# A change to a kernel

A Trainium2 kernel in raw Bass. Each change is traced through the code before it is run; then its result is given, and at the end why.

## The inputs

From the reference program:

~~~python
D_MODEL = 1024
BATCH = 1
SEQ = 256
DEPTH = 2
HEAD_DIM = 64
N_HEADS = D_MODEL // HEAD_DIM
N_MIXERS = 4
GROUP_HEADS = N_HEADS // N_MIXERS
GROUP_WIDTH = GROUP_HEADS * HEAD_DIM
D_FF = 4 * D_MODEL
NORM_EPS = 1e-6
Q_BLOCK = 128
NEG_INF = -1e30
FORCE = 1e30
TINY = 1e-30
N_BUCKETS = 32
MAX_DISTANCE = 128
N_BIAS_HEADS = 3 * GROUP_HEADS
MOBA_BLOCK = 256
MOBA_TOPK = 3
MOBA_Q_CHUNK = 64
NSA_KV_DIM = HEAD_DIM
CMP_LEN = 32
CMP_STRIDE = 16
CMP_HIDDEN = 256
SLC_LEN = 64
SLC_TOPN = 4
WINDOW = 512
DIFF_HALF = HEAD_DIM // 2
SPLIT_SIZES = ((GROUP_WIDTH,) * 3
               + (GROUP_WIDTH,) * 3
               + (GROUP_WIDTH,)
               + (NSA_KV_DIM,) * 6
               + (3 * GROUP_HEADS,)
               + (GROUP_WIDTH,) * 3)
D_IN = sum(SPLIT_SIZES)
GRID_W = 64
CTX_LEN = 256
N_MIXERS_2 = 3
CHUNK = 64
EPS = 1e-6
ALPHA = (2 * DEPTH) ** 0.25
BETA = (8 * DEPTH) ** -0.25
M_INNER = 2 * D_MODEL
M_HEADS = 4
M_DV = M_INNER // M_HEADS
M_DQK = M_DV // 2
def setup_inputs(seed=0):
    out = dict(first_inputs(seed))
    for name, value in second_inputs(seed + 1).items():
        if name != "x":
            out[name + "_2"] = value
    return out
def setup_inputs(seed=0):
    import zlib
    import numpy as np
    out = dict(_drawn_inputs(seed))
    spreads = {}
    factors = {'cmp_pos_k': 8.0,
     'cmp_pos_v': 3.117,
     'diff_lambda': 3.555,
     'ada_b_2': 5.054,
     'ffn_conv_b_2': 8.0,
     'm_conv_b_2': 8.0,
     'm_w_gates_2': 3.162,
     'm_norm_g_2': 8.0,
     'a_w_dq_2': 8.0,
     'a_q_norm_2': 8.0,
     'a_w_uq_2': 8.0,
     'a_w_dkv_2': 3.552,
     'a_kv_norm_2': 8.0,
     'a_w_out_2': 3.721}
    for name, (base, spread) in spreads.items():
        noise = np.random.default_rng([zlib.crc32(name.encode()), seed]).standard_normal(out[name].shape)
        drawn = base * np.exp(spread * noise) if base else spread * noise
        out[name] = jnp.asarray(drawn.astype(out[name].dtype))
    for name, factor in factors.items():
        out[name] = (out[name] * factor).astype(out[name].dtype)
    return out
~~~

## The kernel

This version passes the check below. Parts that the changes do not touch are left out, as marked.

~~~python
import math
from contextlib import ExitStack
import numpy as np
import concourse.bass as bass
from concourse import mybir
P = 128
F32 = mybir.dt.float32
ALU = mybir.AluOpType
ACT = mybir.ActivationFunctionType
AX = mybir.AxisListType.X
D = 1024
KD = D // P
# ... lines 13 to 22 left out
BANKS = 8
# ... lines 24 to 31 left out
ALPHA = (2 * DEPTH) ** 0.25
# ... lines 33 to 35 left out
MK = 16
# ... lines 37 to 43 left out
    def add(self, name, count=1):
        self.at[name] = self.n
        self.n += count
# ... lines 47 to 52 left out
    def add(self, name, count=1):
        if self.held is not None:
            assert count == 1
            if self.n % BANKS == self.at[self.held] % BANKS:
                self.n += 1
                self.skipped[self.held] += 1
        super().add(name, count)
# ... lines 60 to 83 left out
UNITS = units()
NU = len(UNITS)
# ... lines 86 to 99 left out
def params_layout():
    p = Plan()
    p.add("cond", 16)
    for l in range(DEPTH):
        p.add(("g_attn", l), KD)
        p.add(("g_mlp", l), KD)
        p.add(("subln", l), 1)
# ... lines 107 to 152 left out
        g.w0, g.s0, g.q0 = self.n, len(self.split), self.q
# ... lines 154 to 168 left out
def stream_plan():
    w = Stream()
    for l in range(DEPTH):
        for i in range(2):
            w.group(("proj", l, i), 8, KD, T, "x", pair=True, gain=("g_attn", l))
        w.group(("nat", l), 4, KD, T, "x", natural=True, gain=("g_attn", l))
# ... lines 175 to 201 left out
def ticket_plan():
# ... lines 203 to 205 left out
    for l in range(DEPTH):
        n.add(("proj", l, 0), 4)
# ... lines 208 to 210 left out
        n.add(("proj", l, 1), 4)
        n.add(("nat", l), 4)
        n.add(("hid", l))
        n.add(("hidT", l))
        for i in range(NU + 3):
# ... lines 216 to 218 left out
            if i < NU:
# ... lines 220 to 224 left out
            if i in (ADA_B + 1, ADA_W + 1):
                n.add(("adaT", l, i // ADA_B - 1))
            if l == 0 and i in CTX_AT:
# ... lines 228 to 239 stand in the diff
        for i in range(1, 4):
            n.add(("up", l, i), 4)
        n.add(("down", l), 4)
# ... lines 243 to 297 left out
N = ticket_plan()
def W(name, i=0):
    return ST.w[name] + i
def G(*name):
    return ST.g[name if len(name) > 1 else name[0]]
# ... lines 303 to 308 left out
def build(nc, tokens, stream, side, params, params1, consts, onehot, out, scratch):
    with ExitStack() as ctx:
# ... lines 311 to 325 left out
        bank_full = [sem(f"bank_full{i}") for i in range(BANKS)]
        bank_free = [sem(f"bank_free{i}") for i in range(BANKS)]
# ... lines 328 to 344 left out
        def par_at(name, i=0, n=1):
            return par[:, PAR(name, i):PAR(name, i) + n]
# ... lines 347 to 351 left out
        for name, n in (("qk", 16 * T), ("x2", 2 * T), ("x3", 512), ("vn", 6 * T), ("vsw", 280), ("mixed", KD * T),
                        ("act", 32 * T), ("bias", 12 * 384), ("cbias", 128), ("hid", 64), ("hrow", 4 * 128), ("hidg", 64), ("lamp", 64), ("kc", 32), ("vc", 64),
                        ("s", 3 * 384), ("t", 4 * 384), ("pt", 2 * 384), ("st", 8 * NU), ("lam", 64),
# ... lines 355 to 366 left out
        hid = region(o("hid"), (4, 16))
        hidg = region(o("hidg"), (4, 16))
        hrow = region(o("hrow"), (4, 128))[0:16]
        lamp = region(o("lamp"), (64,))
# ... lines 371 to 375 left out
        st = region(o("st"), (NU, 8))
        lam = region(o("lam"), (64,))
# ... lines 378 to 457 left out
        dve_own, act_own = sem("dve_own"), sem("act_own")
# ... lines 459 to 479 left out
        gate_exp = sem("gate_exp_ready")
        pair_ready, pool_own = sem("head_squares_added"), sem("pool_own")
        cond_exp = sem("condition_exp_ready")
        gelu_arg = sem("gelu_argument_ready")
        gelu_exp = sem("gelu_exp_ready")
        lam_sum = sem("lambda_sums_ready")
        lam_exp = sem("lambda_exp_ready")
        out_copied = sem("out_copied")
        def ps(n, lo=0, hi=512):
            return bank[n % BANKS][:, lo:hi]
# ... lines 490 to 503 left out
        x_from = {("proj", 0, 0): "xT", ("up", 0, 0): ("out", 0), ("proj", 1, 0): ("down", 0), ("up", 1, 0): ("out", 1)}
# ... lines 505 to 508 left out
        def scaled_by(a):
            return a[:, 0:1, 0:T].to_broadcast([P, 2, T])
# ... lines 511 to 520 left out
        def _(sp):
# ... lines 522 to 553 left out
            def load_side(l, j):
                if j < SIDE + CMP_W:
                    n = N(("rms", 2 * l)) if j < SIDE else N(("hid", l))
# ... lines 557 to 565 left out
            for l in range(DEPTH):
                first = ST.w[("proj", l, 0)] + (4 if l else 6)
# ... lines 568 to 585 left out
        def _(pe):
# ... lines 587 to 594 left out
            def linear(g, first=0, end=None):
                N0 = N(g.name)
                for k in range(first, g.K if end is None else end):
                    w, j, q = g.w0 + k // g.kc, k % g.kc, g.q0 + k
                    if j == 0:
                        pe.wait_ge(slot_done, w + 1)
                    pe.wait_ge(x_done, q + 1)
                    cols = SLOT // g.kc
                    a = [ws[:, (g.s0 + k // g.kc) % 2, i, j * cols:(j + 1) * cols] for i in range(2)]
                    x = [split_x(q, i) for i in range(2)]
                    for p in range(g.tickets):
                        n, c = place(g, p)
                        if k == 0 and c == 0:
                            if n >= BANKS:
                                pe.wait_ge(bank_free[n % BANKS], n // BANKS)
                        for i, (wi, xi) in enumerate(((0, 0), (0, 1), (1, 0))):
                            first, last = k == i == c == 0, k == g.K - 1 and i == 2 and (c > 0 or not g.pair)
                            if not g.natural:
                                ins = mm(ps(n, c, c + g.T), a[wi][:, p * P:(p + 1) * P], x[xi], start=first, stop=last)
                            else:
                                nh = g.tickets // (g.T // P)
                                width = 396 if nh == 2 and g.T == T and p % 2 else 512
                                ins = mm(ps(n, 0, width), x[xi][:, (p // nh) * P:(p // nh + 1) * P],
                                         a[wi][:, (p % nh) * 512:(p % nh) * 512 + width], start=first, stop=last)
                        if k == g.K - 1:
                            if c or not g.pair:
                                ins.then_inc(bank_full[n % BANKS], 1)
                        elif p == g.tickets - 1:
                            ins.then_inc(chunk_done, 1)
            def summed_tail(g, i, lo):
# ... lines 625 to 661 left out
                for j, name in enumerate(("mean", "var")):
                    n = N((name, i))
                    pe.wait_ge(bank_free[n % BANKS], n // BANKS)
                    mm(ps(n, 0, g.T), con[:, CON("sums") + j:CON("sums") + j + 1].to_broadcast([P, P]), psum[:, 0:g.T],
                       start=True, stop=True).then_inc(bank_full[n % BANKS], 1)
            def summed_linear(name, i, lo):
                g = G(*name)
                linear(g, 0, g.K - 2)
# ... lines 670 to 694 left out
            keep_warm(N(("proj", 0, 0)), T, T, 3)
# ... lines 696 to 699 left out
            keep_warm(N(("proj", 0, 0)), T, T, 5)
# ... lines 701 to 709 left out
            def spread_sum(i):
# ... lines 711 to 714 left out
                mm(ps(n, 0, T), con[:, CON("sums") + 2:CON("sums") + 3].to_broadcast([P, P]), relu[:, 1, 0:T],
                   start=True, stop=True).then_inc(bank_full[n % BANKS], 1)
            for l in range(DEPTH):
                linear(G("proj", l, 0), 0, 3)
                group_sums(2 * l)
                linear(G("proj", l, 0), 3, 4)
                spread_sum(2 * l)
                linear(G("proj", l, 0), 4, 6)
# ... lines 723 to 728 left out
                linear(G("proj", l, 0), 6)
                if l == 0:
                    pe.wait_ge(dma_con, 16)
                linear(G("proj", l, 1))
                linear(G("nat", l), 0, 6)
                pe.wait_ge(dma_con, 16)
                pe.wait_ge(x3_ready, seen(x3_ready))
                n = N(("hid", l))
# ... lines 737 to 744 left out
                linear(G("nat", l), 6)
                n = N(("hidT", l))
                if n >= BANKS:
                    pe.wait_ge(bank_free[n % BANKS], n // BANKS)
                pe.wait_ge(bank_free[N(("hid", l)) % BANKS], N(("hid", l)) // BANKS + 1)
# ... lines 750 to 756 stand in the diff
                        pe.wait_ge(hid_ready, seen(hid_ready))
                        n = N(("kc", l))
                        if n >= BANKS:
                            pe.wait_ge(bank_free[n % BANKS], n // BANKS)
                        for j in range(2):
                            ins = mm(ps(n, 0, 16), par1_at(("w2k", l), 128 * j, 128), hidg[:, j, :],
# ... lines 763 to 767 left out
                        for j in range(2):
                            ins = mm(bank[n % BANKS][0:16, 0:64], hidg[:, 2 + j, :],
                                     par1_at(("w2v", l), 64 * j, 64), start=(j == 0), stop=(j == 1))
                        ins.then_inc(bank_full[n % BANKS], 1)
                    if i < NU and UNITS[i]["kind"] == "cmp":
                        for n in (N(("kc", l)), N(("vc", l))):
                            pe.wait_ge(bank_free[n % BANKS], n // BANKS + 1)
                    if i < NU:
# ... lines 776 to 825 left out
                    if 0 <= i - 2 < NU:
# ... lines 827 to 833 left out
                            for t in range(2):
                                ins = nc.tensor.transpose(bank[n % BANKS][0:16, t * P:(t + 1) * P],
                                                          s[:, 16 * t:16 * t + 16], ident)
                        else:
# ... lines 838 to 843 stand in the diff
                        if u["first"]:
                            if n >= BANKS:
                                pe.wait_ge(bank_free[n % BANKS], n // BANKS)
                        pe.wait_ge(bank_free[N(("PT", l, j)) % BANKS], N(("PT", l, j)) // BANKS + 1)
# ... lines 848 to 851 left out
                        else:
                            if u["v"][0] == "vn":
                                v = [vn[:, u["v"][1], t, 64 * u["h"]:64 * u["h"] + 64] for t in range(2)]
                            else:
                                v0 = 0 if u["kind"] == "slc" else 64
                                v = [vsw[:, t, v0:v0 + 64] for t in range(2)]
                            mm(ob[:, 0:256], v[0], pt[:, 0:256], start=u["first"], stop=False)
# ... lines 859 to 870 stand in the diff
                spread_sum(2 * l + 1)
                seen(rstd_ready, 2)
                linear(G("up", l, 0), 4)
                for i in range(1, 4):
                    linear(G("up", l, i))
                linear(G("down", l))
# ... lines 877 to 880 left out
            for i in range(4):
                linear(G("m_up", i))
# ... lines 883 to 892 left out
            linear(G("m_v", 0))
# ... lines 894 to 900 left out
            for h in range(1, MH):
                linear(G("m_v", h))
            pe.wait_ge(bank_free[N("m_aT") % BANKS], N("m_aT") // BANKS + 1)
            for h in range(MH):
                for z in range(2):
# ... lines 906 to 909 left out
                    mm(ps(n), ident[f, r:r + 1].to_broadcast([32, P]), rows[f, 0, :], start=True, stop=True).then_inc(bank_full[n % BANKS], 1)
                linear(G("m_qk", h), 0, 4)
# ... lines 912 to 917 left out
                linear(G("m_qk", h), 4)
# ... lines 919 to 928 left out
                linear(G("m_og", h), 0, 3)
# ... lines 930 to 938 left out
                linear(G("m_og", h), 3, 5)
                pe.wait_ge(rden_ready, seen(rden_ready))
                for z in range(2):
# ... lines 942 to 945 left out
                    mm(ps(n), ident[f, r:r + 1].to_broadcast([32, P]), rows[f, 2, :], start=True, stop=True).then_inc(bank_full[n % BANKS], 1)
                linear(G("m_og", h), 5)
# ... lines 948 to 961 left out
            def ffn(l):
                for i in range((NFF // 2, 6)[l]):
                    linear(G("ffn_in", l, i))
# ... lines 965 to 968 left out
            linear(G("a_dkv"))
            linear(G("a_dq"))
# ... lines 971 to 974 left out
            linear(G("a_ukv"))
            linear(G("a_v"))
            for i in range(2):
                linear(G("a_uq", i))
# ... lines 979 to 1029 left out
        def _(act_):
# ... lines 1031 to 1049 left out
            def feed_to(q_):
                while fed["q"] <= q_:
                    q = fed["q"]
                    g, k, _, _, before = ST.chunks[q]
                    s_ = g.s0 + k // g.kc
                    weights_to(s_)
                    if g.src == "ffa":
                        act_.wait_ge(ffa_ready, NFF * g.name[1] + k + 1)
                    elif g.fresh is not None:
                        act_.wait_ge(h_ready, KD * g.fresh + k + 1)
                    elif g.name in x_from:
                        n = N(x_from[g.name]) + k // 2
                        act_.wait_ge(bank_free[n % BANKS], n // BANKS + 1)
                    elif g.src == "act":
                        act_.wait_ge(act_ready, 16 * g.name[1] + k // 2 + 1)
                    if before is not None:
                        act_.wait_ge(*chunk_end(before))
                    if g.gain:
                        do(split_x(q, 0), source(g, k), ACT.Identity, scale=par_at(g.gain, k)).then_inc(x_high, 1)
                    else:
                        do(split_x(q, 0), source(g, k), ACT.Copy).then_inc(x_high, 1)
                    fed["q"] += 1
                    if (k % g.kc == 1 or k == g.K - 1) and follows(s_):
                        weights_to(s_ + 1)
            def feed(g, more=0):
                feed_to(g.q0 + g.K - 1 + more)
# ... lines 1076 to 1085 left out
            def sums_within(i, g):
                feed_to(g.q0 + 4)
                group_sums_out(i)
                feed_to(g.q0 + 5)
                rstd(N(("rms", i)), T, D)
            def rstd(n, cols, count):
                act_.wait_ge(bank_full[n % BANKS], n // BANKS + 1)
                do(stat[:, 1, 0:cols], ps(n, 0, cols), ACT.Ln, bias=eps[:, :], scale=1.0 / count).then_inc(bank_free[n % BANKS], 1)
                act_.wait_ge(bank_free[n % BANKS], n // BANKS + 1)
                do(stat[:, 0, 0:cols], stat[:, 1, 0:cols], ACT.Exp, scale=-0.5).then_inc(rstd_ready, 1)
            for l in range(DEPTH):
                g = G("proj", l, 0)
# ... lines 1098 to 1105 left out
                else:
                    feed_to(g.q0)
                    pair_squares(("down", 0), 0)
                    feed_to(g.q0 + 2)
# ... lines 1110 to 1115 left out
                do(lam[:, 8:10], ps(n, 0, 2), ACT.Copy).then_inc(bank_free[n % BANKS], 1)
                if l == 0:
                    do(hid[:, 0, :], par_at("cond", 0, 16), ACT.Exp, scale=-1.0).then_inc(cond_exp, 1)
                feed(G("proj", l, 1))
                feed_to(G("nat", l).q0 + 2)
                n = N(("proj", l, 1), 3)
# ... lines 1122 to 1129 left out
                feed(G("nat", l))
                n = N(("rT", l))
                act_.wait_ge(bank_free[n % BANKS], n // BANKS + 1)
                for t in range(2):
                    n = N(("nat", l), 2 * t)
                    act_.wait_ge(bank_full[n % BANKS], n // BANKS + 1)
                    do(vn[:, 0:2, t, :], pair_of(n), ACT.Copy, scale=lam[:, 8 + t:9 + t]).then_inc(bank_free[n % BANKS], 1)
                    n += 1
                    act_.wait_ge(bank_full[n % BANKS], n // BANKS + 1)
                    do(vn[:, 2, t, :], ps(n, 0, T), ACT.Copy, scale=lam[:, 8 + t:9 + t])
                    do(vsw[:, t, :], ps(n, T, T + 140), ACT.Copy, scale=lam[:, 8 + t:9 + t]).then_inc(bank_free[n % BANKS], 1)
                act_.wait_ge(bank_free[N(("nat", l), 1) % BANKS], N(("nat", l), 1) // BANKS + 1)
                act_.wait_ge(bank_free[N(("nat", l), 3) % BANKS], N(("nat", l), 3) // BANKS + 1)
                do(lam[:, 16:40].rearrange("p (a b) -> p a b", a=2), vsw[:, :, 128:140], ACT.Exp, scale=-1.0
# ... lines 1144 to 1152 stand in the diff
                        do(kcT, ps(n, 0, 16), ACT.Copy).then_inc(bank_free[n % BANKS], 1)
                        n = N(("vc", l))
                        act_.wait_ge(bank_full[n % BANKS], n // BANKS + 1)
                        do(vc[0:16, :], bank[n % BANKS][0:16, 0:64], ACT.Copy).then_inc(bank_free[n % BANKS], 1)
                    if i < NU:
                        u, s, t = UNITS[i], sbuf[:, i % 3, :], tbuf[:, i % 2, :]
                        act_.wait_ge(logits_ready, seen(logits_ready))
                        if u["kind"] == "sb":
                            do(t, s, ACT.Abs).then_inc(act_own, 1)
                            act_.wait_ge(act_own, own(act_own))
                            do(t, t, ACT.Exp, scale=-1.0).then_inc(act_own, 1)
                            act_.wait_ge(act_own, own(act_own))
                            do(t, t, ACT.Ln, bias=one[:, :]).then_inc(exp_ready, 1)
                        elif u["kind"] == "cmp":
                            do(s[:, 0:16], s[:, 0:16], ACT.Exp, bias=st[:, i, 0:1])
                            do(s[:, 16:32], s[:, 16:32], ACT.Exp, bias=st[:, i, 1:2]).then_inc(exp_ready, 1)
                        else:
                            do(s[:, 0:128], s[:, 0:128], ACT.Exp, bias=st[:, i, 0:1], accum_out=st[:, i, 2:3])
                            do(s[:, 128:384], s[:, 128:384], ACT.Exp, bias=st[:, i, 1:2],
# ... lines 1172 to 1177 left out
                    if 0 <= i - 1 < NU and UNITS[i - 1]["kind"] == "sb":
                        s = sbuf[:, (i - 1) % 3, :]
                        act_.wait_ge(arg_ready, seen(arg_ready))
                        do(s, s, ACT.Exp).then_inc(sb_ready, 1)
# ... lines 1182 to 1187 left out
                    if 0 <= i - 2 < NU:
# ... lines 1189 to 1194 left out
                            do(ptb[:, j % 2, :], ps(n, 0, 384), ACT.Copy).then_inc(bank_free[n % BANKS], 1)
                    if 0 <= i - 3 < NU and UNITS[i - 3]["last"]:
                        u, n = UNITS[i - 3], N(("O", l, i - 3))
# ... lines 1198 to 1203 stand in the diff
                rstd(N(("dfn", l)), 512, HD)
                act_.wait_ge(dfn_ready, l + 1)
                feed(G("out", l))
                g = G("up", l, 0)
                feed_to(g.q0)
                pair_squares(("out", l), 0)
                feed_to(g.q0 + 2)
# ... lines 1211 to 1226 left out
            def scale_residual(fresh, lo, half):
                act_.wait_ge(h_ready, KD * (fresh + 1))
                if fresh > 0:
                    for k in range(half * KD // 2, (half + 1) * KD // 2):
                        ins = do(xT[:, k, lo:], xT[:, k, lo:], ACT.Identity, scale=fold[:, 4, k:k + 1], bias=fold[:, 5, k:k + 1])
# ... lines 1232 to 1234 left out
                do(x, x, ACT.Copy, scale=ALPHA).then_inc(scaled_ready, 1)
            def centre_tap(dst, n, cols, w, b):
                return do(dst, ps(n, 0, cols), ACT.Identity, scale=w[:, 1:2], bias=b)
            for i in range(5):
                if i < 4:
                    nxt = G("m_up", i)
                for k in range(KD):
                    if i < 4:
                        feed_to(nxt.q0 + k)
                    if i and 1 <= k < 3:
                        for p in range(2 * k - 2, 2 * k):
# ... lines 1246 to 1250 left out
                            centre_tap(mqk[:, j % 4, :], n, T2, par_at("mconv_w", 3 * j, 3), par_at("mconv_b", j))
# ... lines 1252 to 1262 left out
            do(grow[64:128, 1, :], grow[64:128, 1, :], ACT.Exp, scale=-1.0).then_inc(act_own, 1)
            act_.wait_ge(act_own, own(act_own))
            do(grow[64:128, 1, :], grow[64:128, 1, :], ACT.Ln, bias=one[64:128, :]).then_inc(lng_ready, 1)
            feed_to(G("m_v", 0).q0 + 9)
            act_.wait_ge(rows_ready, seen(rows_ready))
            do(rows[0:64, 1, :], rows[0:64, 1, :], ACT.Exp, scale=-1.0).then_inc(floor_ready, 1)
# ... lines 1269 to 1278 left out
            for h in range(MH):
                g = G("m_qk", h)
                feed_to(g.q0 + 5)
                if h:
                    rstd(N(("m_rms", h - 1)), T2, T2)
                for z, spans in enumerate((((0, 512), (640, 1280), (1408, 1536)), ((0, 128), (256, 1152), (1280, 1536)))):
                    feed_to(g.q0 + 5 + 5 * z)
                    act_.wait_ge(D_ready, seen(D_ready))
                    for lo, hi in spans:
                        ins = do(mP[:, z, lo:hi], mP[:, z, lo:hi], ACT.Exp, scale=-1.0)
                    ins.then_inc(E_ready, 1)
                feed(g)
                for j in range(4):
                    n = N(("m_qk", h), j)
                    act_.wait_ge(bank_full[n % BANKS], n // BANKS + 1)
                    (do(mqk[:, j, :], ps(n), ACT.Copy, scale=1.0 if j < 2 else 1.0 / 16)).then_inc(bank_free[n % BANKS], 1)
# ... lines 1295 to 1306 left out
            def layer_norm(i, lo, name, g=None):
# ... lines 1308 to 1316 left out
                do(stat[:, 1, 0:cols], ps(n, 0, cols), ACT.Square, scale=1.0 / D).then_inc(msq_ready, 1)
# ... lines 1318 to 1320 left out
                do(stat[:, 0, 0:cols], stat[:, 1, 0:cols], ACT.Exp, scale=-0.5).then_inc(rstd_ready, 1)
                act_.wait_ge(fold_ready, i + 1)
                for k in range(KD):
                    act_.wait_ge(z_ready, KD * i + k + 1)
                    if i == 3:
                        do(xT[:, k, lo:], xT[:, k, lo:], ACT.Identity, scale=fold[:, 4, k:k + 1], bias=fold[:, 5, k:k + 1]
                           ).then_inc(ln_ready, 1)
                        continue
                    for seg in range(lo // T, 2):
                        t = slice(seg * T, seg * T + T)
                        ins = do(hT[:, k, t], xT[:, k, t], ACT.Identity, scale=fold[:, 1 - seg, k:k + 1],
                                 bias=fold[:, 3 - seg, k:k + 1])
                    ins.then_inc(h_ready, 1)
                    feed_to(g.q0 + k)
            def ffn(l, lo):
                groups, per = ((NFF // 2, 2), (6, 4))[l]
                for i in range(groups + 1):
# ... lines 1338 to 1341 left out
                    for k in range(KD):
                        feed_to(nxt.q0 + k)
                        for p in range(before):
# ... lines 1345 to 1351 left out
                            centre_tap(ctmp[:, j % 4, lo:], n, T2 - lo, par_at(("fconv_w", l), 3 * j, 3),
                                       par_at(("fconv_b", l), j)).then_inc(centre_ready, 1)
# ... lines 1354 to 1410 left out
            for i in range(2 * AH + 4):
                if i < 2 * AH:
                    n = N(("aS", i))
                    act_.wait_ge(amax_ready, seen(amax_ready))
                    do(ap_[:, i % 3, :], ps(n), ACT.Exp, bias=ast[:, i, 1:2], scale=A_SCALE,
# ... lines 1416 to 1446 left out
        def _(dve):
# ... lines 1448 to 1452 left out
            def weights_to(s_):
                while fed["w"] <= s_:
                    i = fed["w"]
                    w = ST.split[i][0]
                    for half in range(2):
                        c = slice(half * SLOT // 2, (half + 1) * SLOT // 2)
                        dve.wait_ge(w_high, 2 * i + half + 1)
                        ins = v.tensor_tensor(ws[:, i % 2, 1, c], ring[:, w % R, c], ws[:, i % 2, 0, c].bitcast(F32), ALU.subtract)
                    ins.then_inc(slot_done, 1)
                    fed["w"] += 1
            def feed_to(q_):
                while fed["q"] <= q_:
                    q = fed["q"]
                    g, k, _, _, before = ST.chunks[q]
                    s_ = g.s0 + k // g.kc
                    weights_to(s_)
                    if g.src == "ffa":
                        dve.wait_ge(ffa_ready, NFF * g.name[1] + k + 1)
                    elif g.fresh is not None:
                        dve.wait_ge(h_ready, KD * g.fresh + k + 1)
                    elif g.name in x_from:
                        n = N(x_from[g.name]) + k // 2
                        dve.wait_ge(bank_free[n % BANKS], n // BANKS + 1)
                    elif g.src == "act":
                        dve.wait_ge(act_ready, 16 * g.name[1] + k // 2 + 1)
                    dve.wait_ge(x_high, q + 1)
                    if g.gain:
                        stt(split_x(q, 1), source(g, k), par_at(g.gain, k), split_x(q, 0).bitcast(F32),
                            ALU.mult, ALU.subtract).then_inc(x_done, 1)
                    else:
                        v.tensor_tensor(split_x(q, 1), source(g, k), split_x(q, 0).bitcast(F32),
                                        ALU.subtract).then_inc(x_done, 1)
                    fed["q"] += 1
                    if (k % g.kc == 1 or k == g.K - 1) and follows(s_):
                        weights_to(s_ + 1)
            def feed(g, more=0):
                feed_to(g.q0 + g.K - 1 + more)
            def residual(name, g):
                for j in range(4):
# ... lines 1492 to 1494 left out
                    if j == 1 and g:
                        feed_to(g.q0)
# ... lines 1497 to 1510 left out
            for l in range(DEPTH):
                lam_init = 0.8 - 0.6 * math.exp(-0.3 * l)
                g = G("proj", l, 0)
# ... lines 1514 to 1517 left out
                if l == 0:
                    dve.wait_ge(cond_exp, 1)
                    v.tensor_scalar(hid[:, 0, :], hid[:, 0, :], 1.0, None, ALU.add).then_inc(dve_own, 1)
                    dve.wait_ge(dve_own, own(dve_own))
                    v.reciprocal(hid[:, 0, :], hid[:, 0, :]).then_inc(dve_own, 1)
                    dve.wait_ge(dve_own, own(dve_own))
                    v.tensor_tensor(cs[:, :, 2 * ADA_B - 2:2 * ADA_B], par_at("cond", 0, 16).rearrange("p (a b) -> p a b", a=KD),
                                    hid[:, 0, :].rearrange("p (a b) -> p a b", a=KD), ALU.mult).then_inc(cs_ready, 1)
                if l == 0:
                    first = G("proj", l, 1).q0
                    dve.wait_ge(dma_bias, 32)
                    for b in range(12):
                        feed_to(first + 2 + b // 2)
# ... lines 1531 to 1535 left out
                g = G("proj", l, 1)
# ... lines 1537 to 1540 left out
                feed_to(G("nat", l).q0 + 2)
# ... lines 1542 to 1552 left out
                prod = lamp.rearrange("p (a c) -> p a c", a=2)
                v.tensor_tensor(prod, dl[:, :, 0, :], dl[:, :, 1, :], ALU.mult).then_inc(dve_own, 1)
                dve.wait_ge(dve_own, own(dve_own))
                v.tensor_reduce(lam[:, 0:2], prod, AX, ALU.add).then_inc(lam_sum, 1)
                feed(G("nat", l))
                n = N(("hid", l))
                dve.wait_ge(bank_full[n % BANKS], n // BANKS + 1)
# ... lines 1560 to 1591 stand in the diff
                        v.reciprocal(hid, hid).then_inc(dve_own, 1)
                        dve.wait_ge(dve_own, own(dve_own))
                        v.tensor_tensor(hidg, hid, gx, ALU.mult).then_inc(hid_ready, 1)
                    if i < NU:
# ... lines 1596 to 1604 left out
                    if i < NU:
                        n = N(("S", l, i))
                        scale = u["kk"] ** -0.5
                        dve.wait_ge(bank_full[n % BANKS], n // BANKS + 1)
                        if u["kind"] == "sb":
                            stt(s, ps(n, 0, 384), scale, par1_at("strict", 0, 384), ALU.mult, ALU.add).then_inc(bank_free[n % BANKS], 1)
                            dve.wait_ge(bank_free[n % BANKS], n // BANKS + 1)
                            v.tensor_scalar(tbuf[:, 2 + i % 2, :], s, 0.0, None, ALU.max).then_inc(logits_ready, 1)
                        elif u["kind"] == "cmp":
                            stt(s[:, 0:32], ps(n, 0, 32), scale, cbias[:, u["h"], :], ALU.mult, ALU.add).then_inc(bank_free[n % BANKS], 1)
                            dve.wait_ge(bank_free[n % BANKS], n // BANKS + 1)
                            v.tensor_reduce(st[:, i, 0:2], s[:, 0:32].rearrange("p (a b) -> p a b", a=2), AX, ALU.max,
                                            negate=True).then_inc(logits_ready, 1)
                        else:
                            stt(s, ps(n, 0, 384), scale, bias[:, u["bias"], :], ALU.mult, ALU.add).then_inc(bank_free[n % BANKS], 1)
                            dve.wait_ge(bank_free[n % BANKS], n // BANKS + 1)
# ... lines 1621 to 1626 stand in the diff
                        dve.wait_ge(exp_ready, seen(exp_ready))
                        if u["kind"] == "sb":
                            t, m = tbuf[:, j % 2, :], tbuf[:, 2 + j % 2, :]
                            for lo, hi in ((0, 128), (128, 384)):
# ... lines 1631 to 1634 left out
                            v.tensor_tensor(s, s, t, ALU.subtract).then_inc(arg_ready, 1)
# ... lines 1636 to 1646 left out
                        v.reciprocal(st[:, j, 4:6], st[:, j, 2:4]).then_inc(dve_own, 1)
                        dve.wait_ge(dve_own, own(dve_own))
                        if "gate" in u:
                            v.tensor_tensor(st[:, j, 4:6], st[:, j, 4:6], gates[:, :, u["gate"]], ALU.mult).then_inc(dve_own, 1)
                            dve.wait_ge(dve_own, own(dve_own))
                        if u.get("c"):
                            v.tensor_scalar(st[:, j, 4:6], st[:, j, 4:6], lam[:, 5:6], None, ALU.mult).then_inc(dve_own, 1)
                            dve.wait_ge(dve_own, own(dve_own))
# ... lines 1655 to 1660 stand in the diff
                ins.then_inc(dve_own, 1)
                dve.wait_ge(dve_own, own(dve_own))
                for n in range(N(("O", l, NU - 1)) - BANKS + 1, N(("O", l, NU - 1)) + 1):
                    dve.wait_ge(bank_free[n % BANKS], n // BANKS + 1)
                feed_to(G("out", l).q0 + 2)
                dve.wait_ge(rstd_ready, seen(rstd_ready))
                m = mixed[:, 6:8, :]
                stt(m, m, lam[:, 6:7], stat[:, 0, :].rearrange("p (a b) -> p a b", a=2), ALU.mult, ALU.mult).then_inc(dfn_ready, 1)
                dve.wait_ge(dfn_ready, own(dfn_ready))
                feed(G("out", l))
# ... lines 1671 to 1684 left out
                if l < DEPTH - 1:
                    residual(("down", l), G("proj", l + 1, 0))
# ... lines 1687 to 1707 left out
            for k in range(KD):
                stt(xT[:, k, LAT:], xT[:, k, LAT:], par_at("g_final", k), stat[:, 0, 0:T], ALU.mult, ALU.mult
                    ).then_inc(dve_own, 1)
                if k:
                    feed_to(G("m_up", 0).q0 + k - 1)
                dve.wait_ge(dve_own, own(dve_own))
                modulate_part(k, 1).then_inc(h_ready, 1)
            for i in range(5):
                if i < 4:
                    nxt = G("m_up", i)
                for k in range(KD):
                    if i < 4:
                        feed_to(nxt.q0 + k)
                    if i and 1 <= k < 5:
# ... lines 1722 to 1724 left out
                        outer_taps(mqk[:, j % 4, :], xm[:, j, :], par_at("mconv_w", 3 * j, 3), 2)
            n = N("m_gates")
            dve.wait_ge(bank_full[n % BANKS], n // BANKS + 1)
            v.tensor_scalar(grow[0:64, 0, :], bank[n % BANKS][0:64, :], par_at("b_gates")[0:64, :], None, ALU.add
                            ).then_inc(slot_done, 1)
            v.tensor_scalar(grow[64:128, 0, :], bank[n % BANKS][64:128, :], par_at("b_gates")[64:128, :], None,
# ... lines 1731 to 1734 left out
            feed_to(G("m_v", 0).q0)
            dve.wait_ge(lng_ready, seen(lng_ready))
            q = G("m_v", 0).q0
            def both_ways(dst, a, b, base, op0, op1, q):
# ... lines 1739 to 1742 left out
                feed_to(q + 1)
# ... lines 1744 to 1746 left out
                feed_to(q + 2)
                dve.wait_ge(dve_own, own(dve_own))
            both_ways(grow[:, 3, :], grow[:, 2, :], grow[:, 1, :], 64, ALU.add, ALU.subtract, q)
            v.tensor_copy(grow[0:64, 4, :], grow[64:128, 3, :]).then_inc(dve_own, 1)
            feed_to(q + 3)
            dve.wait_ge(dve_own, own(dve_own))
            v.tensor_tensor(grow[0:64, 5, :], grow[0:64, 0, :], grow[0:64, 4, :], ALU.subtract).then_inc(dve_own, 1)
            feed_to(q + 4)
# ... lines 1755 to 1765 left out
            def normed_head(h, half):
                if half == 0:
                    dve.wait_ge(rstd_ready, seen(rstd_ready))
                for k in range(4 * h + 2 * half, 4 * h + 2 * half + 2):
                    ins = stt(hs[:, k, :], hs[:, k, :], par_at("m_norm", k), stat[:, 0, :], ALU.mult, ALU.mult)
                ins.then_inc(hs_ready, 1)
                dve.wait_ge(hs_ready, own(hs_ready))
            for h in range(MH):
                g = G("m_qk", h)
                feed_to(g.q0 + 1)
# ... lines 1776 to 1778 left out
                for z in range(2):
                    feed_to(g.q0 + 3 + 5 * z)
# ... lines 1781 to 1783 left out
                    for s_ in range(4):
                        parts = [spans[z][s_]] if (z, s_) != (1, 0) else [(0, 128), (256, 512)]
                        for lo, hi in parts:
                            ins = v.tensor_scalar(mP[:, z, OFF[s_] + lo - T_AT[s_]:OFF[s_] + hi - T_AT[s_]], ps(n, lo, hi),
                                                  aT[:, s_, r:r + 1], 0.0, ALU.subtract, ALU.max)
                    ins.then_inc(bank_free[n % BANKS], 1)
                    dve.wait_ge(bank_free[n % BANKS], n // BANKS + 1)
                    feed_to(g.q0 + 4 + 5 * z)
# ... lines 1792 to 1796 left out
                    feed_to(g.q0 + 5 + 5 * z)
                    if h and z == 0:
                        for half in range(2):
                            feed_to(g.q0 + 6 + half)
# ... lines 1801 to 1813 left out
                gates = G("m_og", h)
                feed_to(gates.q0 + 4)
# ... lines 1816 to 1822 left out
                v.reciprocal(rows[0:64, 2, :], rows[0:64, 2, :]).then_inc(rden_ready, 1)
                feed_to(gates.q0 + 5)
                for z in range(2):
# ... lines 1826 to 1831 left out
                    if z == 0:
                        feed_to(gates.q0 + 6)
                dve.wait_ge(bank_free[n % BANKS], n // BANKS + 1)
                v.tensor_tensor(mP[:, 0, :], mP[:, 0, :], mP[:, 1, :], ALU.add).then_inc(W_ready, 1)
                feed(gates, int(h < MH - 1))
# ... lines 1837 to 1843 left out
            def folded(i, l, s_, mod_by):
                g, b = par_at(("ln_g", l, s_), 0, KD), par_at(("ln_b", l, s_), 0, KD)
                if mod_by:
                    for seg in range(2):
                        at = 2 * KD * mod_by[1] + 1 - seg
                        shift, scale = (mod[:, mod_by[0], c:c + 2 * KD - 1:2] for c in (at, at + 2 * KD))
                        v.tensor_tensor(fold[:, 1 - seg, :], scale, g, ALU.mult)
                        v.tensor_tensor(fold[:, 3 - seg, :], scale, b, ALU.mult).then_inc(dve_own, 1)
                        dve.wait_ge(dve_own, own(dve_own))
                        v.tensor_tensor(fold[:, 3 - seg, :], fold[:, 3 - seg, :], shift, ALU.add)
                scale = ALPHA if mod_by else 1.0
                v.tensor_scalar(fold[:, 4, :], g, scale, None, ALU.mult)
                v.tensor_scalar(fold[:, 5, :], b, scale, None, ALU.mult).then_inc(fold_ready, 1)
# ... lines 1857 to 1869 left out
            def layer_norm(i, lo, g=None):
# ... lines 1871 to 1876 left out
                stt(stat[:, 0, 0:cols], ps(m, 0, cols), 1.0 / D, stat[:, 1, 0:cols], ALU.mult, ALU.subtract
# ... lines 1878 to 1883 left out
                for k in range(KD):
# ... lines 1885 to 1891 left out
                    if k != 1 and g:
                        feed_to(g.q0 + max(k - 1, 0))
            def ffn(l, segs):
                lo = segs[0] * T
                groups, per = ((NFF // 2, 2), (6, 4))[l]
                for i in range(groups + 1):
# ... lines 1898 to 1900 left out
                    for k in range(KD):
                        feed_to(nxt.q0 + k)
                        if 1 <= k < 1 + before:
# ... lines 1904 to 1908 left out
                            outer_taps(ctmp[:, j % 4, lo:], raw, par_at(("fconv_w", l), 3 * j, 3), len(segs))
# ... lines 1910 to 1935 left out
            for k in range(2):
                ins = stt(ckv[:, k, :], ckv[:, k, :], par_at("kv_norm", k), stat[:, 0, :], ALU.mult, ALU.mult)
# ... lines 1938 to 1948 left out
            for i in range(2 * AH + 1):
# ... lines 1950 to 1960 left out
                if i:
                    j = i - 1
                    dve.wait_ge(bank_free[N(("aS", j)) % BANKS], N(("aS", j)) // BANKS + 1)
                    v.reciprocal(ast[:, j, 3:4], ast[:, j, 2:3]).then_inc(dve_own, 1)
# ... lines 1965 to 2033 left out
        put(("subln", l), np.tile(x["diff_subln"][l], 2)[:, None])
# ... lines 2035 to 2054 left out
def pack_stream(x):
# ... lines 2056 to 2096 left out
    gates = np.zeros((MK * P, P), np.float32)
# ... lines 2098 to 2141 left out
~~~

## The check

Each version is built for the chip and then run in the instruction-level simulator with its race detector on. The run must end, and the outputs must be finite and agree with the reference within bounds. A version can fail by a data race, a semaphore race, a deadlock, NaN or inf, wrong values, a read of memory that it has not written, or a refusal by the build. The simulator fills memory that was never written with NaN and refuses most reads of bytes that still belong to an earlier tile.

## Change 1, to the kernel above

~~~diff
--- before.py
+++ after.py
@@ -228,12 +228,13 @@
                 n.add(("xC", i - CTX_AT[0]))
             if 0 <= i - 2 < NU:
                 n.add(("PT", l, i - 2))
+            if i == NU + 1:
+                n.add(("out", l), 4)
             if 0 <= i - 3 < NU and UNITS[i - 3]["first"]:
                 n.add(("O", l, i - 3))
             elif 0 <= i - 3 < NU:
                 n.at[("O", l, i - 3)] = n.at[("O", l, i - 4)]
         n.add(("dfn", l))
-        n.add(("out", l), 4)
         n.add(("up", l, 0), 4)
         n.add(("sq", 2 * l + 1))
         n.add(("rms", 2 * l + 1))
@@ -750,7 +751,7 @@
                 for i in range(4):
                     ins = nc.tensor.transpose(ps(n, 16 * i, 16 * i + 16), hrow[:, i, :], ident[0:16, 0:16])
                 ins.then_inc(bank_full[n % BANKS], 1)
-                for n in range(N(("hidT", l)) - BANKS + 1, N(("hidT", l)) + 1):
+                for n in range(N(("proj", l, 1)), N(("proj", l, 1)) + 4):
                     pe.wait_ge(bank_free[n % BANKS], n // BANKS + 1)
                 for i in range(NU + 3):
                     if i == CMP_AT:
@@ -838,6 +839,11 @@
                             for t in range(3):
                                 ins = nc.tensor.transpose(ps(n, t * P, (t + 1) * P), s[:, t * P:(t + 1) * P], ident)
                         ins.then_inc(bank_full[n % BANKS], 1)
+                    if i > NU:
+                        linear(G("out", l), i - NU - 1, i - NU)
+                    if i == 3:
+                        for n in range(N(("nat", l)), N(("nat", l)) + 4):
+                            pe.wait_ge(bank_free[n % BANKS], n // BANKS + 1)
                     if 0 <= i - 3 < NU:
                         j = i - 3
                         u, n = UNITS[j], N(("O", l, j))
@@ -859,12 +865,13 @@
                             ins = mm(ob[:, 128:256], v[1], pt[:, 256:384], start=False, stop=u["last"])
                         if u["last"]:
                             ins.then_inc(bank_full[n % BANKS], 1)
+                linear(G("out", l), 2, 3)
                 n = N(("dfn", l))
                 pe.wait_ge(sq_ready, seen(sq_ready))
                 if n >= BANKS:
                     pe.wait_ge(bank_free[n % BANKS], n // BANKS)
                 mm(ps(n), halves, relu[:, 0, :], start=True, stop=True).then_inc(bank_full[n % BANKS], 1)
-                linear(G("out", l))
+                linear(G("out", l), 3)
                 linear(G("up", l, 0), 0, 3)
                 group_sums(2 * l + 1)
                 linear(G("up", l, 0), 3, 4)
@@ -1144,9 +1151,10 @@
                    ).then_inc(gate_exp, 1)
                 act_.wait_ge(lam_sum, seen(lam_sum))
                 do(lam[:, 2:4], lam[:, 0:2], ACT.Exp).then_inc(lam_exp, 1)
-                act_.wait_ge(gelu_arg, l + 1)
-                do(hid, hidg, ACT.Exp, scale=-2.0 * math.sqrt(2.0 / math.pi)).then_inc(gelu_exp, 1)
                 for i in range(NU + 3):
+                    if i == 1:
+                        act_.wait_ge(gelu_arg, l + 1)
+                        do(hid, hidg, ACT.Exp, scale=-2.0 * math.sqrt(2.0 / math.pi)).then_inc(gelu_exp, 1)
                     if i == CMP_AT:
                         n = N(("kc", l))
                         act_.wait_ge(bank_full[n % BANKS], n // BANKS + 1)
@@ -1198,6 +1206,8 @@
                         act_.wait_ge(bank_full[n % BANKS], n // BANKS + 1)
                         half = slice(u["row"], u["row"] + 64)
                         do(mixed[half, u["chunk"], :], bank[n % BANKS][half, 0:T], ACT.Copy).then_inc(bank_free[n % BANKS], 1)
+                    if i == NU:
+                        feed_to(G("out", l).q0 + 1)
                 act_.wait_ge(bank_free[N(("O", l, NU - 1)) % BANKS], N(("O", l, NU - 1)) // BANKS + 1)
                 squares(relu[:, 0, :].rearrange("p (a b) -> p a b", a=2), mixed[:, 6:8, :])
                 feed_to(G("out", l).q0 + 2)
@@ -1560,32 +1570,9 @@
                 for i in range(4):
                     ins = v.tensor_copy(hrow[:, i, :], bank[n % BANKS][32 * i:32 * i + 16, 0:P])
                 ins.then_inc(bank_free[n % BANKS], 1)
-                n = N(("hidT", l))
-                dve.wait_ge(bank_full[n % BANKS], n // BANKS + 1)
-                v.tensor_copy(hid.rearrange("p a b -> p (a b)"), ps(n, 0, 64)).then_inc(bank_free[n % BANKS], 1)
-                dve.wait_ge(bank_free[n % BANKS], n // BANKS + 1)
-                gx = lamp.rearrange("p (a b) -> p a b", a=4)
-                v.tensor_tensor(gx, hid, hid[:, :, 15:16].to_broadcast([P, 4, 16]), ALU.add).then_inc(dve_own, 1)
-                dve.wait_ge(dve_own, own(dve_own))
-                v.tensor_tensor(hidg, gx, gx, ALU.mult).then_inc(dve_own, 1)
-                dve.wait_ge(dve_own, own(dve_own))
-                v.tensor_scalar(hidg, hidg, 0.044715, 1.0, ALU.mult, ALU.add).then_inc(dve_own, 1)
-                dve.wait_ge(dve_own, own(dve_own))
-                v.tensor_tensor(hidg, hidg, gx, ALU.mult).then_inc(gelu_arg, 1)
-                dve.wait_ge(lam_exp, seen(lam_exp))
-                v.tensor_tensor(lam[:, 4:5], lam[:, 3:4], lam[:, 2:3], ALU.subtract)
-                v.tensor_scalar(lam[:, 6:7], par_at(("subln", l)), 1.0 - lam_init, None, ALU.mult).then_inc(dve_own, 1)
-                dve.wait_ge(dve_own, own(dve_own))
-                v.tensor_scalar(lam[:, 5:6], lam[:, 4:5], -lam_init, None, ALU.add)
-                dve.wait_ge(gate_exp, seen(gate_exp))
-                v.tensor_scalar(lam[:, 16:40], lam[:, 16:40], 1.0, None, ALU.add).then_inc(dve_own, 1)
-                dve.wait_ge(dve_own, own(dve_own))
-                v.reciprocal(lam[:, 16:40], lam[:, 16:40]).then_inc(dve_own, 1)
-                dve.wait_ge(dve_own, own(dve_own))
-                gates = lam[:, 16:40].rearrange("p (a b) -> p a b", a=2)
                 dve.wait_ge(cbias_ready, 1)
                 for i in range(NU + 1):
-                    if i == 1:
+                    if i == 2:
                         dve.wait_ge(gelu_exp, l + 1)
                         v.tensor_scalar(hid, hid, 1.0, None, ALU.add).then_inc(dve_own, 1)
                         dve.wait_ge(dve_own, own(dve_own))
@@ -1621,6 +1608,31 @@
                             v.tensor_reduce(st[:, i, 0:1], s[:, 0:128], AX, ALU.max, negate=True)
                             v.tensor_reduce(st[:, i, 1:2], s[:, 128:384], AX, ALU.max, negate=True
                                             ).then_inc(logits_ready, 1)
+                    if i == 0:
+                        n = N(("hidT", l))
+                        dve.wait_ge(bank_full[n % BANKS], n // BANKS + 1)
+                        v.tensor_copy(hid.rearrange("p a b -> p (a b)"), ps(n, 0, 64)).then_inc(bank_free[n % BANKS], 1)
+                        dve.wait_ge(bank_free[n % BANKS], n // BANKS + 1)
+                        gx = lamp.rearrange("p (a b) -> p a b", a=4)
+                        v.tensor_tensor(gx, hid, hid[:, :, 15:16].to_broadcast([P, 4, 16]), ALU.add).then_inc(dve_own, 1)
+                        dve.wait_ge(dve_own, own(dve_own))
+                        v.tensor_tensor(hidg, gx, gx, ALU.mult).then_inc(dve_own, 1)
+                        dve.wait_ge(dve_own, own(dve_own))
+                        v.tensor_scalar(hidg, hidg, 0.044715, 1.0, ALU.mult, ALU.add).then_inc(dve_own, 1)
+                        dve.wait_ge(dve_own, own(dve_own))
+                        v.tensor_tensor(hidg, hidg, gx, ALU.mult).then_inc(gelu_arg, 1)
+                    if i == 1:
+                        dve.wait_ge(lam_exp, seen(lam_exp))
+                        v.tensor_tensor(lam[:, 4:5], lam[:, 3:4], lam[:, 2:3], ALU.subtract)
+                        v.tensor_scalar(lam[:, 6:7], par_at(("subln", l)), 1.0 - lam_init, None, ALU.mult).then_inc(dve_own, 1)
+                        dve.wait_ge(dve_own, own(dve_own))
+                        v.tensor_scalar(lam[:, 5:6], lam[:, 4:5], -lam_init, None, ALU.add)
+                        dve.wait_ge(gate_exp, seen(gate_exp))
+                        v.tensor_scalar(lam[:, 16:40], lam[:, 16:40], 1.0, None, ALU.add).then_inc(dve_own, 1)
+                        dve.wait_ge(dve_own, own(dve_own))
+                        v.reciprocal(lam[:, 16:40], lam[:, 16:40]).then_inc(dve_own, 1)
+                        dve.wait_ge(dve_own, own(dve_own))
+                        gates = lam[:, 16:40].rearrange("p (a b) -> p a b", a=2)
                     if i >= 1:
                         j = i - 1
                         u, s = UNITS[j], sbuf[:, j % 3, :]
@@ -1655,6 +1667,7 @@
                         end = 32 if u["kind"] == "cmp" else 384
                         v.tensor_scalar(s[:, 0:w], s[:, 0:w], st[:, j, 4:5], None, ALU.mult)
                         v.tensor_scalar(s[:, w:end], s[:, w:end], st[:, j, 5:6], None, ALU.mult).then_inc(p_ready, 1)
+                feed_to(G("out", l).q0 + 1)
                 dve.wait_ge(bank_free[N(("adaT", l, 1)) % BANKS], N(("adaT", l, 1)) // BANKS + 1)
                 for c in (16, 64):
                     ins = v.tensor_scalar(mod[:, l, c:c + 16], mod[:, l, c:c + 16], 1.0, None, ALU.add)
~~~

### Trace

1. Hunks in order.
- `ticket_plan`: `("out", l)`, 4 tickets, moves from after `dfn` into the unit loop at `i == NU + 1`, after PT and before O.
- PE: the wait before the unit loop shrinks from the eight tickets ending at `hidT` to the four of `("proj", l, 1)`.
- PE, in the loop: `linear(G("out", l), i - NU - 1, i - NU)` for `i > NU`, and waits on the four `nat` banks at `i == 3`.
- PE, after the loop: out chunk 2 before `dfn`, and chunks 3 on after it.
- ACT: the gelu Exp (`hidg` to `hid`) moves into the loop at `i == 1`. `feed_to(out.q0 + 1)` is added at `i == NU`.
- DVE: the gelu argument (`hid`, `lamp`, `hidg`) moves to `i == 0` after the logits. The lambda and gate work (`lam`) moves to `i == 1`. The second gelu half moves from `i == 1` to `i == 2`. `feed_to(out.q0 + 1)` is added after the loop.

2. Gelu chain. Could the moved waits form a cycle? DVE at i=0 makes the S(0) logits, then raises `gelu_arg`. ACT at i=0 needs only those logits, and at i=1 it waits `gelu_arg, l + 1`. DVE at i=1 needs S(1), `lam_exp` (raised by ACT before the loop), `gate_exp` (likewise) and `exp_ready` of unit 0, which ACT gives at i=0. DVE at i=2 waits `gelu_exp`, already issued by ACT at the top of i=1. No cycle there.

3. `hid_ready`. PE waits for it at `i == CMP_AT`, and DVE now raises it at the top of its i=2, before needing S(2). DVE at i=1 needs S(1). If `CMP_AT` were 1, PE could stop before S(1). Its value is in a left-out line and stays open. For any value from 2 up to the first `cmp` unit the chain runs.

4. Bytes of the gelu work. `prod` and `gx` share `lamp`. The `tensor_reduce` reading `prod` precedes the write of `gx` on DVE, and between them DVE waits for `bank_full` of `hid`, which PE raises after its `x_done` waits for `nat` chunks that DVE feeds after that reduce. `hid` is rewritten by ACT only after `gelu_arg`, raised by the last op of the DVE chain. After `gelu_arg`, `hidg` is updated only after `gelu_exp`. Each DVE step keeps its wait, `bank_free` or `dve_own`, as the Trainium skill on VectorE demands for a same-engine read-after-write. These are ordered.

5. `gates` and `lam[:, 5:6]`. No reader comes before the `i >= 1` block with j=0, printed after the `i == 1` block. The write of `lam[:, 5:6]` is followed by two `dve_own` round trips before use. The name exists before the first read.

6. PE waits dropped before the loop. The old range covered `nat`, `hid` and `hidT`. The first reader of `vn` or `vsw` on PE is the O matmul at i=3, and the new wait on all four `nat` tickets stands directly ahead of it. `proj 1` is still waited on for q and k. Reused banks carry their own `bank_free` waits. That narrowing holds up.

7. Feeding out chunks 0 and 1 on ACT at i=NU. By then copies of O up to unit NU-3 have been issued. The source is `mixed` chunks 0 and 1, from heads well before the end if units go by mixer. An ACT read of an ACT write needs completion, and `bank_full` of a later ticket in that bank, gated on PE by `bank_free`, gives it. DVE's low half waits `x_high, q + 1`. The unit order is not printed.

8. Ticket numbers at the end of the unit loop. `("dfn", l)` works on `mixed[:, 6:8, :]`, the differential heads. ACT waits for `bank_free` of `O(NU-1)` right before squaring exactly those chunks, which fits those heads being last. Each has two maps, the second scaled by `lam[:, 5:6]` under `u.get("c")`. So take `first` at NU-2 and NU-4. Let PT(NU-1) = a, added at i=NU+1. Then out = a+1..a+4, O(NU-2) = a+5, and O(NU-1) takes the same a+5. `dfn` = a+6.

9. Banks for out. Leaving out the xC tickets that layer 0 adds, the earlier tickets going back are PT(NU-2)=a-1, O(NU-4)=a-2, PT(NU-3)=a-3, S(NU-1)=a-4, PT(NU-4)=a-5, S(NU-2)=a-6, O(NU-6)=a-7. Out reuses the banks of a-7..a-4. All four are released by ACT or DVE before PE's i=NU+1 or during work that does not depend on it. O at a+5 reuses a-3. PE's own `bank_free` waits are met, and chunk 0 and 1 matmuls run.

10. Who else counts over these tickets? DVE, after its unit loop, is unchanged:
`for n in range(N(("O", l, NU - 1)) - BANKS + 1, N(("O", l, NU - 1)) + 1): dve.wait_ge(bank_free[n % BANKS], n // BANKS + 1)`.
Before the change these eight tickets were S, PT and O, in layer 0 also xC, all released without further DVE work. Now the range is a-2..a+5, which includes out at a+1..a+4. DVE therefore waits for the release of the out banks.

11. Can those be released first? Release needs the results of `linear(G("out", l))` over all of its K chunks. PE raises `bank_full` only at `k == g.K - 1`. For chunk 2 PE waits `x_done, q + 1`, and DVE raises it in `feed_to(G("out", l).q0 + 2)`, the line after the waiting loop. The rest comes from `feed(G("out", l))`, later still. DVE waits on out, out waits on DVE: a cycle on every schedule.

12. Under which unit order would it not occur? If the last group began at NU-3 or earlier (an NSA triple at the end), O(NU-1) would be numbered below out and the range would miss it. A single-unit group at the end (stick-breaking) gives O(NU-1) above out as well, so it hangs too. `units()` is left out, so this condition rests on the evidence in step 8.

13. Remaining places. The subclass's `assert count == 1` applies only with `held` set, and the setting lines are left out. `up` now takes a+7..a+10, two of them in out banks. Its chunks already wait for out's release through `x_from`, so that reuse adds no cycle.

14. Weighing. The gelu reordering and the PE narrowing close. The decisive place is the unchanged DVE range over `bank_free`, which now includes out's tickets before DVE has fed out's chunk 2. With the last O group one or two units long, the forecast is a deadlock in layer 0. The doubt is the hidden unit order.

Verdict before the run: it deadlocks (chance of passing: 24 in 100).

### Result

The version deadlocked.

~~~text
DeadlockException: Deadlock detected!
simulate(): machine quiescent with 48 timeline(s) still parked — deadlock:
  core 0 I-14822: parked on SemWait { wait: SyncWait { sync_type: semaphore, id: 114, ant_name: Some("bank_full3"), wait_mode: sem_ge_imm, wait_value: Some(15), wait_reg: None }, receive_overhead_ns: 8 }
  core 0 I-1595: parked on SemWait { wait: SyncWait { sync_type: semaphore, id: 109, ant_name: Some("input_split"), wait_mode: sem_ge_imm, wait_value: Some(27), wait_reg: None }, receive_overhead_ns: 29 }
~~~

## Trying a fix

Step 11 names it. `input_split` at 27 is likely PE's `x_done` wait for out's third chunk, after 24 earlier chunks; `bank_full3` at 15 is ticket 115, likely `dfn`, awaited by ACT. DVE's range over `bank_free` must cover every O release, and no out ticket.

~~~diff
--- before.py
+++ after.py
@@ -1674,5 +1674,5 @@
                 ins.then_inc(dve_own, 1)
                 dve.wait_ge(dve_own, own(dve_own))
-                for n in range(N(("O", l, NU - 1)) - BANKS + 1, N(("O", l, NU - 1)) + 1):
+                for n in [N(("O", l, i)) for i in range(NU)]:
                     dve.wait_ge(bank_free[n % BANKS], n // BANKS + 1)
                 feed_to(G("out", l).q0 + 2)
~~~

DVE now waits only for releases that ACT gives in the unit loop, so it feeds chunk 2 and then reaches `dfn`. Each O matmul follows its PT release, so those stay covered. Later increments on an O bank come after PE's `bank_free` wait, so the older counts are safe. The remaining risk is a second fault in early feeding of `mixed` or in left-out lines that use the new numbering. Chance of passing: 82 in 100.

The patched version passed the check.

The run confirms that taking out's tickets from DVE's wait removes the deadlock; the patched version was not run on a chip. The patch cures the fault and gives up nothing of the change. "must cover every O release" is too strong if it asks a separate wait for each: before the change the loop had waits only for the eight tickets that end at the last O, so not a separate one for every O ticket. The waits on the older O tickets are not shown to be needed.

## Why change 1 failed

The rule comes from the code: an engine must not wait on work that needs its own later instruction. In the kernel before the change, out was added after `dfn`, above DVE's range of eight tickets, and this placing kept the loop safe. The semaphore cycle is in the program, so a chip would hang too (not run).

The trace in hindsight. Steps 10 and 11 decided it, and they hold. Step 6 is incomplete: the old eight tickets were `hidT`, `hid`, four `nat` and also the last two of `("proj", l, 1)`.

Steps 7, 8, 9 and 12 rested on the left-out `units()`. The hang shows that O(NU-1) was numbered above out. If 115 is `dfn`, no number was skipped and, as step 8 supposes, only one O ticket follows out, then a = 109, out is 110 to 113 and the last O is 114. The message does not tell a pair from a single last unit. The open doubt in step 3 about `CMP_AT` is settled for the simulator, since the patched version keeps the gelu order and passes.

To carry over. When PSUM ticket numbers are moved, recheck every wait written as a range of tickets, and ask for each ticket newly inside it whether its release needs an instruction that the waiting engine issues later.
